# A change to a kernel

A Trainium2 kernel in raw Bass. Each change is traced through the code before it is run; then its result is given, and at the end why.

## The inputs

From the reference program:

~~~python
D_MODEL = 1024
BATCH = 1
SEQ = 512
DEPTH = 2
DEC_BATCH = 1
DEC_SEQ = 64
PAST_LEN = 512
CHUNK = 64
PLE_DIM = 256
HEAD_DIM = 64
NORM_EPS = 1e-6
NEG_BIG = -1e30
TINY = 1e-30
Q_BLOCK = 128
D_FF = 2816
MLA_HEADS = 6
MLA_Q_LORA = 256
MLA_KV_LORA = 128
MLA_NOPE = 64
MLA_ROPE = 32
MLA_V = 64
ROPE_BASE = 10000.0
SWA_HEADS = 6
SWA_KV_HEADS = 2
SWA_WINDOW = 128
SWA_WIN_CHUNKS = SWA_WINDOW // CHUNK
HG_HEADS = 4
HG_KEY = 64
HG_VAL = 64
MLA_IN = MLA_Q_LORA + MLA_KV_LORA + MLA_ROPE
SWA_IN = (SWA_HEADS + 2 * SWA_KV_HEADS) * HEAD_DIM
HG_IN = HG_HEADS * (2 * HG_KEY + 2 * HG_VAL)
D_IN = MLA_IN + SWA_IN + HG_IN
D_MIX = MLA_HEADS * MLA_V + SWA_HEADS * HEAD_DIM + HG_HEADS * HG_VAL
kernel_name = 'hybrid_mla_swa_hgrn2_streaming_step'
_drawn_inputs = setup_inputs
def setup_inputs(seed: int = 0) -> dict:
    key = jax.random.key(seed)
    ks = jax.random.split(key, 40)
    it = iter([ks[j] for j in range(40)])
    nrm = lambda shape, scale: jax.random.normal(next(it), shape, jnp.float32) * scale
    gain = lambda shape: 1.0 + 0.05 * jax.random.normal(next(it), shape, jnp.float32)
    return {
        'x_prompt': nrm((BATCH, SEQ, D_MODEL), 1.0),
        'x_sample': nrm((DEC_BATCH, DEC_SEQ, D_MODEL), 1.0),
        'p_prompt': nrm((DEPTH, BATCH, SEQ, PLE_DIM), 1.0),
        'p_sample': nrm((DEPTH, DEC_BATCH, DEC_SEQ, PLE_DIM), 1.0),
        'cache_mla_ckv': nrm((DEPTH, DEC_BATCH, PAST_LEN, MLA_KV_LORA), 1.0),
        'cache_mla_krope': nrm((DEPTH, DEC_BATCH, PAST_LEN, MLA_ROPE), 1.0),
        'cache_swa_k': nrm((DEPTH, DEC_BATCH, SWA_WINDOW, SWA_KV_HEADS, HEAD_DIM), 1.0),
        'cache_swa_v': nrm((DEPTH, DEC_BATCH, SWA_WINDOW, SWA_KV_HEADS, HEAD_DIM), 1.0),
        'state_hgrn': nrm((DEPTH, DEC_BATCH, HG_HEADS, HG_KEY, HG_VAL), 0.5),
        'ffn1_norm': gain((DEPTH, D_MODEL)),
        'ffn1_up': nrm((DEPTH, D_MODEL, 2 * D_FF), D_MODEL ** -0.5),
        'ffn1_down': nrm((DEPTH, D_FF, D_MODEL), D_FF ** -0.5),
        'mix_norm': gain((DEPTH, D_MODEL)),
        'w_in': nrm((DEPTH, D_MODEL, D_IN), D_MODEL ** -0.5),
        'mla_q_norm': gain((DEPTH, MLA_Q_LORA)),
        'mla_w_uq': nrm((DEPTH, MLA_Q_LORA, MLA_HEADS * (MLA_NOPE + MLA_ROPE)), MLA_Q_LORA ** -0.5),
        'mla_kv_norm': gain((DEPTH, MLA_KV_LORA)),
        'mla_w_ukv': nrm((DEPTH, MLA_KV_LORA, MLA_HEADS * (MLA_NOPE + MLA_V)), MLA_KV_LORA ** -0.5),
        'swa_sinks': nrm((DEPTH, SWA_HEADS), 0.5),
        'hg_lb_logits': nrm((DEPTH, HG_HEADS * HG_KEY), 0.5),
        'hg_out_norm': gain((DEPTH, HG_VAL)),
        'w_out': nrm((DEPTH, D_MIX, D_MODEL), D_MIX ** -0.5),
        'ffn2_norm': gain((DEPTH, D_MODEL)),
        'ffn2_up': nrm((DEPTH, D_MODEL, 2 * D_FF), D_MODEL ** -0.5),
        'ffn2_down': nrm((DEPTH, D_FF, D_MODEL), D_FF ** -0.5),
        'ple_norm': gain((DEPTH, D_MODEL)),
        'ple_gate': nrm((DEPTH, D_MODEL, D_MODEL), D_MODEL ** -0.5),
        'ple_proj': nrm((DEPTH, PLE_DIM, D_MODEL), PLE_DIM ** -0.5),
        'final_norm': gain((D_MODEL,)),
    }
def setup_inputs(seed=0):
    import zlib
    import numpy as np
    out = dict(_drawn_inputs(seed))
    spreads = {}
    factors = {'mla_q_norm': 8.0, 'swa_sinks': 8.0, 'hg_out_norm': 3.408, 'ple_norm': 4.861}
    for name, (base, spread) in spreads.items():
        noise = np.random.default_rng([zlib.crc32(name.encode()), seed]).standard_normal(out[name].shape)
        drawn = base * np.exp(spread * noise) if base else spread * noise
        out[name] = __import__('jax').numpy.asarray(drawn.astype(out[name].dtype))
    for name, factor in factors.items():
        out[name] = (out[name] * factor).astype(out[name].dtype)
    return out
~~~

## The kernel

This version passes the check below. Parts that the changes do not touch are left out, as marked.

~~~python
from contextlib import ExitStack
import numpy as np
import concourse.bass as bass
from concourse import mybir
F32 = mybir.dt.float32
F32R = mybir.dt.float32r
U8 = mybir.dt.uint8
ALU = mybir.AluOpType
ACT = mybir.ActivationFunctionType
AX = mybir.AxisListType
P = 128
DEPTH, D_MODEL, D_FF = 2, 1024, 2816
PROMPT, SAMPLE, PAST = 512, 64, 512
TOK = PROMPT + SAMPLE
HALF = TOK // 2
KD = D_MODEL // P
EPS, TINY = 1e-6, 1e-30
CHUNK_W = KD * P
FF_GROUPS = (8, 8, 6)
ROPE, NOPE = 32, 64
MLA_SCALE = (NOPE + ROPE) ** -0.5
SWA_SCALE = 64 ** -0.5
NEG = -1e30
FAR = 1e33
W_SLOTS, RAW_SLOTS, AHEAD = 4, 2, 3
# ... lines 26 to 41 left out
PAR = dict(mix=0, ffn2=8, ple=16, next=24, q_norm=32, kv_norm=34, hg_out=35, sink=36)
PAR_W = 42
# ... lines 44 to 53 left out
def plan():
    stored, items, uses, freed, raw = {}, {}, {}, [], {}
# ... lines 56 to 61 left out
        stored[name] = len(stored)
# ... lines 63 to 72 left out
        before = PARTS * PAIR_NO[f, g, q]
# ... lines 74 to 118 left out
DR, CH, US, FREED, RAW, AT_PLACE = plan()
N_DR, N_CH, N_PAIRS = len(DR), len(CH), len(PAIR_NO)
ITEM = {i: name for name, i in CH.items()}
PAD_US = -len(US) % 4
N_US = len(US) + PAD_US
# ... lines 124 to 162 left out
    def __init__(self, ctx, nc, name, per, seed=0):
        self.sem = ctx.enter_context(nc.semaphore(name))
        self.per, self.seed = per, seed
    def at(self, layer, count, more=0):
        return layer * self.per + (count + self.seed) + more
def hybrid_step(nc, x_t, p_t, w_all, uq, ukv, par_d, logits_d, cos_sin, ident_d, ones_d, head_ones_d, comb_d,
# ... lines 169 to 171 left out
    with ctx:
        base = -(-nc.sbuf_base // 64) * 64
        top = [base]
        def place(name, shape, dt=F32, at=None):
            size = int(np.prod(shape[1:])) * (1 if dt == U8 else 4)
            offset = top[0] if at is None else at
            if at is None:
                top[0] += -(-size // 32) * 32
            return nc.alloc_sbuf_tensor_at(name, shape, dt, offset=offset)
        T_BYTES = TOK * 4
        h = place("h", [P, KD, TOK])
        region = [top[0], top[0] + 2 * KD * T_BYTES]
        top[0] += 4 * KD * T_BYTES
        w_hi = place("w_hi", [P, W_SLOTS, CHUNK_W], F32R)
        w_lo = place("w_lo", [P, W_SLOTS, CHUNK_W], F32R)
# ... lines 187 to 189 left out
        par = place("par", [P, PAR_W])
# ... lines 191 to 198 left out
        eps = place("eps", [P, 1])
# ... lines 200 to 220 left out
        gate = place("gate", [P, 2, TOK], at=dense_at)
        val = place("val", [P, 2, TOK], at=dense_at + 2 * T_BYTES)
# ... lines 223 to 228 left out
        S = place("S", [P, 2, N_HG + 2, 64])
# ... lines 230 to 241 left out
        def arena(i):
# ... lines 243 to 253 left out
            m.tq = place(f"tq_{i}", [P, TOK], at=hid_at + 2 * T_BYTES)
            m.cq1_sq = place(f"cq1_sq_{i}", [P, TOK], at=hid_at)
            m.kr = place(f"kr_{i}", [P, TOK], at=hid_at + T_BYTES)
            m.c_root = place(f"c_root_{i}", [P, TOK], at=hid_at + 2 * T_BYTES)
            m.A = place(f"A_{i}", [P, 2, N_HG, 64], at=hid_at + 3 * T_BYTES)
            m.swvT = place(f"swvT_{i}", [P, TOK], at=hid_at + 5 * T_BYTES)
            m.eG = place(f"eG_{i}", [P, 2, TOK], at=hid_at + 6 * T_BYTES)
            m.lv_q = m.eG
            m.qG = place(f"qG_{i}", [P, 2, TOK], at=hid_lo_at)
            m.fx = place(f"fx_{i}", [P, 2, TOK], at=hid_lo_at + 2 * T_BYTES)
            m.lv_e = place(f"lv_e_{i}", [P, 2, TOK], at=hid_lo_at + 2 * T_BYTES)
            m.vT = place(f"vT_{i}", [P, 2, TOK], at=hid_lo_at + 4 * T_BYTES)
            m.kdT = place(f"kdT_{i}", [P, 2, N_HG, 64], at=hid_lo_at + 4 * T_BYTES)
            m.kd = place(f"kd_{i}", [P, 2, TOK], at=hid_lo_at + 6 * T_BYTES)
# ... lines 268 to 270 left out
            def over(name, shape):
                t = place(name, shape, at=off[0])
                off[0] += -(-int(np.prod(shape[1:])) * 4 // 32) * 32
                assert off[0] <= xg_at + 2 * KD * T_BYTES
                return t
            m.kT = over(f"kT_{i}", [P, 2, PROMPT + PAST + SAMPLE])
            m.qT = over(f"qT_{i}", [P, 2, TOK])
            m.prob = over(f"prob_{i}", [P, 2, 2, 512])
            m.probT = over(f"probT_{i}", [P, 2, 2, 512])
            m.scaled_id = over(f"scaled_id_{i}", [P, 2, 2, P])
            m.stat = over(f"stat_{i}", [P, 2, 8])
# ... lines 282 to 290 stand in the diff
            return 2 * (u % (2 if beside_hgrn(u) else 4))
        def beside_hgrn(u):
            return US["ckv"] <= u <= US["swq2"]
        def hg_bank(name):
            return 6 - 2 * (STEPS.index(name) % 2)
        def hg_flat(name):
# ... lines 297 to 307 left out
        def ev(name, per, seed=0):
            return Event(ctx, nc, name, per, seed)
# ... lines 310 to 319 left out
        made = ev("made", N_US, 8)
# ... lines 321 to 329 left out
        root_done = ev("root_done", 6)
        inverted = ev("inverted", 4)
        passed = ev("passed", 0)
        const_in = ev("const_in", 0)
        gain_in = ev("gain_in", 0)
        x_in = [ev(f"x_in{t}", 0) for t in range(KD)]
# ... lines 336 to 341 stand in the diff
        last_sq = ev("last_sq", 0)
        last_sum = ev("last_sum", 0)
        last_root = ev("last_root", 0)
        last_inv = ev("last_inv", 0)
        lb_step = ev("lb_step", 0)
        lb_exp = ev("lb_exp", 0)
# ... lines 348 to 402 left out
        h_emb = ev("h_emb", 8)
        y_done = ev("y_done", 0)
        token_half = (slice(0, HALF), slice(HALF, TOK))
        stored = ev("stored", 16 * 10)
# ... lines 407 to 469 left out
        def _(sp):
            m = arenas[0]
            def load(layer, name, wait=True):
                place, no = RAW[name]
                if no > 1 or layer:
                    sp.wait_ge(wlo_ready.sem, wlo_ready.at(layer - (no == 1), BEFORE[name] + 1))
                sp.dma_start(raw_home(name), w_all[layer * N_DR + DR[name]]).then_inc(raw_in[place].sem, 16)
            for name in ORDER[0:RAW_SLOTS]:
                load(0, name)
            for dst, src in ((ones[:, :], ones_d), (cs[:, :], cos_sin), (ident[:, :], ident_d),
                             (head_ones[:, :], head_ones_d), (comb[:, :, :], comb_d), (dist[:, :], dist_d),
                             (diag[:, :], diag_d), (lbl[:, :, :], logits_d)):
                sp.dma_start(dst, src).then_inc(const_in.sem, 16)
            for L, m in enumerate(arenas):
                inputs = DR["ffn1.2.up6"]
                for name in ORDER[0 if L else RAW_SLOTS:inputs]:
                    if name == "ffn1.0.down2":
                        sp.wait_ge(made.sem, made.at(L, US["ffn1.0.up8"] + 1))
                    load(L, name)
                sp.wait_ge(made.sem, made.at(L, US["ffn1.2.up0"] + 1))
                if L == 0:
                    sp.dma_start(mask_f[:, :, :], mask_d).then_inc(mask_in.sem, 16)
                sp.dma_start(par[:, :], par_d[L]).then_inc(layer_in.sem, 16)
                sp.dma_start(uq_w[:, :, :, :], uq[L]).then_inc(layer_in.sem, 16)
                sp.dma_start(ckv[:, PROMPT:PROMPT + PAST], ckv_c[L]).then_inc(layer_in.sem, 16)
                sp.dma_start(swk[:, PROMPT:PROMPT + 128], swk_c[L]).then_inc(layer_in.sem, 16)
                sp.dma_start(swv[:, 4, :], swv_c[L]).then_inc(layer_in.sem, 16)
                sp.dma_start(S[:, :, S_SAMPLE, :], hg_s[L]).then_inc(layer_in.sem, 16)
# ... lines 498 to 500 left out
                sp.wait_ge(made.sem, made.at(L, US["swq2"] + 1))
                for a in range(2):
                    sp.dma_start(m.kT[64:96, a, PROMPT:PROMPT + PAST], krope_c[L]).then_inc(late_in.sem, 16)
                sp.dma_start(m.kT[96:100, :, :], late_k_d).then_inc(late_in.sem, 16)
                sp.dma_start(m.qT[96:100, :, :], late_q_d).then_inc(late_in.sem, 16)
                sp.dma_start(m.ukv_w[:, :, :], ukv[L]).then_inc(late_in.sem, 16)
                sp.wait_ge(c_norm.sem, c_norm.at(L, 5))
                sp.dma_start(ckv_o[L, :, 0:PROMPT], ckv[:, 0:PROMPT]).then_inc(stored.sem, 16)
                sp.dma_start(ckv_o[L, :, PROMPT:TOK], ckv[:, PROMPT + PAST:]).then_inc(stored.sem, 16)
                sp.dma_start(krope_o[L], krs[64:96, :]).then_inc(stored.sem, 16)
                sp.wait_ge(drained.sem, drained.at(L, US["swq2"] + 1))
                sp.dma_start(swk_o[L, 0], swk[:, PROMPT - 128:PROMPT]).then_inc(stored.sem, 16)
                sp.dma_start(swk_o[L, 1], swk[:, PROMPT + 64:]).then_inc(stored.sem, 16)
                sp.dma_start(swv_o[L, 0], swv[:, 3, :]).then_inc(stored.sem, 16)
                sp.dma_start(swv_o[L, 1, 0:64], swv[64:128, 4, :]).then_inc(stored.sem, 16)
                sp.dma_start(swv_o[L, 1, 64:128], swv[0:64, 5, :]).then_inc(stored.sem, 16)
                sp.wait_ge(S_ready.sem, S_ready.at(L, S_ready.per))
                sp.dma_start(hg_o[L, 0], S[:, :, N_HG - 2, :]).then_inc(stored.sem, 16)
                sp.dma_start(hg_o[L, 1], S[:, :, S_SAMPLE + 1, :]).then_inc(stored.sem, 16)
                sp.wait_ge(stored.sem, stored.at(L, stored.per))
                by_itself(sp)
                for name in ORDER[n_mix:]:
                    if name == "ffn2.2.up6":
# ... lines 524 to 534 stand in the diff
            act.dma_start(par[:, :], par_d[DEPTH]).then_inc(gain_in.sem, 16)
            for t in range(KD):
                act.dma_start(h[:, t, :], x_t[:, t, :]).then_inc(x_in[t].sem, 16)
            def split_hi(layer, n):
                s, name = n % W_SLOTS, ITEM[n]
                at = pair_item(name)
                if at is None:
# ... lines 542 to 549 left out
                if n >= W_SLOTS or layer:
                    signal, count = FREED[(n - W_SLOTS) % N_CH]
                    signal = made if signal == "made" else part_made
                    act.wait_ge(signal.sem, signal.at(layer - (n < W_SLOTS), count))
                if at is None:
                    act.activation(w_hi[:, s, :], raw_home(name), ACT.Copy).then_inc(whi_ready.sem, 1)
                else:
                    count = len(ITEM_PARTS[i])
                    act.activation(item_slot(w_hi, n, count), item_raw(q, i), ACT.Copy).then_inc(whi_ready.sem, 1)
            def step(layer, n):
                if n + AHEAD < N_CH:
                    split_hi(layer, n + AHEAD)
                elif layer + 1 < DEPTH:
                    split_hi(layer + 1, n + AHEAD - N_CH)
            def root(layer, use, scale, out, k):
                act.wait_ge(made.sem, made.at(layer, US[use] + 1))
# ... lines 566 to 578 left out
            for t in range(KD):
                act.activation(sq8[:, t, :], h[:, t, :], ACT.Square).then_inc(x_sq.sem, 1)
# ... lines 581 to 583 left out
            def ffn(L, f):
                for g, pairs in enumerate(FF_GROUPS):
# ... lines 586 to 594 left out
                    for t in range(pairs):
# ... lines 596 to 608 left out
                        if not split:
                            act.activation(m.hid_hi[:, t, :], val[:, b, :], ACT.Copy).then_inc(hidhi_ready.sem, 1)
# ... lines 611 to 616 left out
                        if f == "ffn2" and g == 2 and t == 3:
                            act.wait_ge(p_in.sem, p_in.at(L, 16))
                            act.activation(p_hi[:, :, :], p_raw[:, :, :], ACT.Copy).then_inc(p_split.sem, 1)
# ... lines 620 to 627 left out
                    for t in range(KD):
                        step(L, CH[f"{f}.{g}.down{t}"])
                        act.wait_ge(drained.sem, drained.at(L, US[f"{f}.{g}.down{t}"] + 1))
                        if f == "ffn1" and t == 0:
                            act.wait_ge(layer_in.sem, layer_in.at(L, layer_in.per))
                        xg_split(t, PAR["mix"] if f == "ffn1" else PAR["ple"], m)
            def mixer_inputs(L):
                for name in W_IN:
# ... lines 636 to 638 left out
                    if name == "q0":
                        act.wait_ge(drained.sem, drained.at(L, US["f1"] + 1))
                        act.activation(m.fx[:, :, :], m.fx[:, :, :], ACT.Exp, scale=-1.0).then_inc(f_exp.sem, 1)
# ... lines 642 to 646 left out
                    if name == "i1":
                        act.wait_ge(G_ready.sem, G_ready.at(L, G_ready.per))
# ... lines 649 to 709 left out
            def softmax_exp(L, u):
# ... lines 711 to 716 left out
                for a in range(1 if v == 4 else 2):
                    if kind == "swa":
                        ins = act.activation(m.prob[:, b, a, 0:nk + 1], score[:, b, a, 0:nk + 1], ACT.Exp,
                                             bias=m.stat[:, b, 2 + a:3 + a], scale=SWA_SCALE,
# ... lines 721 to 723 left out
                    elif v < 4:
                        act.activation(m.prob[:, b, a, 0:nk], s_pair(x)[:, a, 0:nk], ACT.Exp,
                                       bias=m.stat[:, b, 2 + a:3 + a], scale=MLA_SCALE,
                                       accum_out=m.stat[:, b, 4 + a:5 + a]).then_inc(s_free[x % 2].sem, 1)
                    else:
                        act.activation(flat[:, 0:nk], s_flat(x)[:, 0:nk], ACT.Exp, bias=m.stat[:, b, 2:3],
                                       scale=MLA_SCALE, accum_out=m.stat[:, b, 4:5]).then_inc(s_free[x % 2].sem, 2)
# ... lines 731 to 742 left out
            def outputs(L, pair, part):
                cols = out_cols[part]
                act.wait_ge(pv_done.sem, pv_done.at(L, VARIANTS * pair + 4 + part))
                act.activation(m.out_raw[:, out_tile(pair), cols], out_flat[:, cols], ACT.Copy).then_inc(out_copied.sem, 1)
# ... lines 747 to 749 left out
            def attention(L):
# ... lines 751 to 755 left out
                for u in range(UNITS):
                    if u + 1 < UNITS:
                        copy_t(L, u + 1)
                    if u == MEAN_SQUARES:
                        for j in range(2):
                            x = X["M", j]
                            made_wait(act, L, x)
                            act.activation(halves(m.tmp[:, j, :]), s_pair(x)[:, :, 0:HALF], ACT.Sqrt,
                                           bias=eps[:, 0:1]).then_inc(s_free[x % 2].sem, 2)
# ... lines 765 to 772 left out
                    if u == 0:
                        act.wait_ge(O_out.sem, O_out.at(L, 4))
                        act.activation(m.tmp[:, 0:2, :], hk[:, :, :], ACT.Square).then_inc(O_sq.sem, 1)
                    if u == HEAD_HI:
                        act.wait_ge(O_norm.sem, O_norm.at(L, 6))
                        act.activation(m.hid_hi[:, 6:8, :], hk[:, :, :], ACT.Copy).then_inc(O_hi.sem, 1)
                outputs(L, PAIRS - 1, 1)
            for L, m in enumerate(arenas):
# ... lines 781 to 785 left out
                for t in range(KD):
                    step(L, CH[f"out{t}"])
                    act.wait_ge(drained.sem, drained.at(L, US[f"out{t}"] + 1))
                    xg_split(t, PAR["ffn2"], m)
                ffn(L, "ffn2")
                follows = L + 1 < DEPTH
                def handed_on(t):
                    act.wait_ge(h_emb.sem, h_emb.at(L, t + 1))
                    xg_split(t, PAR["next"], arenas[L + 1])
                for half in range(2):
                    step(L, CH[f"proj{half}"])
                    for t in range(4 * half, 4 * half + 4):
                        step(L, CH[f"gate{t}"])
                        if t == 0:
# ... lines 800 to 805 stand in the diff
                        act.activation(gate[:, t % 2, :], gate[:, t % 2, :], ACT.Sigmoid) \
# ... lines 807 to 819 stand in the diff
            dve.memset(eps[:, :], EPS).then_inc(drained.sem, 4)
            dve.memset(sink8[:, :], 0.0)
            dve.memset(lb[:, :], 0.0)
            dve.memset(zero[:, :], 0.0)
            def split_lo(layer, n):
                s, at = n % W_SLOTS, pair_item(ITEM[n])
                dve.wait_ge(whi_ready.sem, whi_ready.at(layer, n + 1))
                if at is None:
                    dve.tensor_tensor(w_lo[:, s, :], raw_home(ITEM[n]), w_hi[:, s, :].bitcast(F32),
                                      ALU.subtract).then_inc(wlo_ready.sem, 1)
                else:
                    _, _, q, i = at
                    count = len(ITEM_PARTS[i])
                    dve.tensor_tensor(item_slot(w_lo, n, count), item_raw(q, i),
                                      item_slot(w_hi, n, count).bitcast(F32), ALU.subtract).then_inc(wlo_ready.sem, 1)
            def step(layer, n):
                if n + AHEAD < N_CH:
                    split_lo(layer, n + AHEAD)
                elif layer + 1 < DEPTH:
                    split_lo(layer + 1, n + AHEAD - N_CH)
            def inverse(layer, use, roots, out, early=None):
                dve.wait_ge(root_done.sem, root_done.at(layer, roots))
                if early is None:
                    dve.reciprocal(out, out).then_inc(drained.sem, 1)
                    dve.wait_ge(drained.sem, drained.at(layer, US[use] + 1))
                else:
                    dve.reciprocal(out, out).then_inc(inverted.sem, 1)
                    dve.wait_ge(inverted.sem, inverted.at(layer, early))
            def scaled(layer, u, out, more=0):
                dve.wait_ge(made.sem, made.at(layer, u + 1, more * 4))
# ... lines 850 to 872 left out
            def limits():
# ... lines 874 to 883 left out
                dve.reciprocal(lbt[:, 3, :], lbt[:, 3, :]).then_inc(lb_step.sem, 1)
                dve.wait_ge(lb_step.sem, 5)
                dve.tensor_tensor(lbt[:, 1, :], lbt[:, 1, :], lbt[:, 3, :], ALU.mult).then_inc(lb_step.sem, 1)
                dve.tensor_tensor(lbt[:, 2, :], lbt[:, 2, :], lbt[:, 3, :], ALU.mult).then_inc(lb_step.sem, 1)
# ... lines 888 to 892 left out
            def add_product(L, f, g, q, j):
# ... lines 894 to 900 left out
                else:
                    dve.wait_ge(made.sem, made.at(L, v0 + 2 * q + 2))
# ... lines 903 to 913 left out
            def ffn(L, f):
                roots = 1 if f == "ffn1" else 5
                for g, pairs in enumerate(FF_GROUPS):
# ... lines 917 to 926 left out
                    for t in range(pairs):
# ... lines 928 to 947 left out
                        dve.tensor_tensor(to, halves(gated[:, b, :]), to, ALU.mult).then_inc(prod_done.sem, 1)
# ... lines 949 to 983 left out
                    for t in range(KD):
                        u = US[f"{f}.{g}.down{t}"]
                        step(L, CH[f"{f}.{g}.down{t}"])
                        dve.wait_ge(made.sem, made.at(L, u + 1))
                        dve.scalar_tensor_tensor(halves(h[:, t, :]), slot(u), 0.5, halves(h[:, t, :]),
                                                 ALU.mult, ALU.add).then_inc(drained.sem, 1)
# ... lines 990 to 1148 left out
            def products(L, n):
# ... lines 1150 to 1160 left out
                dve.tensor_tensor(part(m.lv_q[:, n % 2, :], True), part(hq[:, j, :], True), part(e, True),
                                  ALU.mult).then_inc(lv_qk.sem, 1)
                dve.tensor_tensor(part(m.lv_k[:, n % 2, :], False), part(hk[:, j, :], False), part(e, False),
                                  ALU.mult).then_inc(lv_qk.sem, 1)
# ... lines 1165 to 1184 left out
            def head_norm(L, u):
                flat = lambda t: t.rearrange("p a n -> p (a n)")
                if u in HEAD_NORM[0:4]:
# ... lines 1188 to 1190 left out
                    dve.reciprocal(part, part).then_inc(O_norm.sem, 1)
                if u == HEAD_NORM[4]:
                    dve.wait_ge(O_norm.sem, O_norm.at(L, 4))
                    dve.scalar_tensor_tensor(flat(hk[:, :, :]), flat(hk[:, :, :]),
                                             par[:, PAR["hg_out"]:PAR["hg_out"] + 1], flat(m.tmp[:, :, :]),
                                             ALU.mult, ALU.mult).then_inc(O_norm.sem, 1)
                if u == HEAD_NORM[5]:
                    dve.wait_ge(O_norm.sem, O_norm.at(L, 5))
                    dve.tensor_tensor(hk[:, :, :], hk[:, :, :], hg[:, :, :], ALU.mult).then_inc(O_norm.sem, 1)
# ... lines 1200 to 1217 left out
            def bias(L, u):
# ... lines 1219 to 1221 left out
                for a in range(2):
# ... lines 1223 to 1233 left out
                    dve.scalar_tensor_tensor(score[rows, b, at, 0:nk], dist[rows, k0:k0 + nk],
                                             -slope / SWA_SCALE, s_pair(x)[rows, a, 0:nk],
                                             ALU.mult, ALU.add).then_inc(s_free[x % 2].sem, 1)
            def bound(L, u):
# ... lines 1238 to 1248 left out
                dve.tensor_scalar(m.stat[:, b, 2:2 + n], m.stat[:, b, 0:n], -SWA_SCALE if kind == "swa" else -MLA_SCALE,
                                  None, ALU.mult).then_inc(bound_done.sem, 1)
            def invert(L, u):
# ... lines 1252 to 1255 left out
                dve.reciprocal(m.stat[:, b, 6:6 + n], m.stat[:, b, 4:4 + n]).then_inc(recip_done.sem, 1)
            def outputs(L, pair, part):
                cols = out_cols[part]
# ... lines 1259 to 1285 left out
            for L, m in enumerate(arenas):
# ... lines 1287 to 1291 left out
                for t in range(KD):
                    step(L, CH[f"out{t}"])
                    u = US[f"out{t}"]
                    dve.wait_ge(made.sem, made.at(L, u + 1))
                    dve.tensor_tensor(halves(h[:, t, :]), slot(u), halves(h[:, t, :]), ALU.add) \
                       .then_inc(drained.sem, 1)
                    if t:
                        xg_rest(L, t - 1, xhi_ready.at(L, 8 + t), PAR["ffn2"], m)
                xg_rest(L, KD - 1, xhi_ready.at(L, 16), PAR["ffn2"], m)
                ffn(L, "ffn2")
                follows = L + 1 < DEPTH
                for half in range(2):
                    step(L, CH[f"proj{half}"])
                    for t in range(4):
                        u = US[f"proj{half}.{t}"]
                        dve.wait_ge(made.sem, made.at(L, u + 1))
                        dve.tensor_copy(halves(pp[:, t, :]), slot(u)).then_inc(drained.sem, 1)
                    for t in range(4 * half, 4 * half + 4):
                        step(L, CH[f"gate{t}"])
                        u = US[f"gate{t}"]
                        if t == 0:
                            inverse(L, "ple.norm", 6, r[:, :], 4)
                        if t == KD - 1 and not follows:
                            continue
                        last = 1 if t == 0 else PAD_US if t == KD - 1 else 0
                        scaled(L, u, halves(gate[:, t % 2, :])).then_inc(drained.sem, 1 + last)
                        if t and follows:
                            xg_rest(L, t - 1, xhi_ready.at(L, 24 + t), PAR["next"], arenas[L + 1])
                        dve.wait_ge(sig_done.sem, sig_done.at(L, t + 1))
                        dve.tensor_tensor(val[:, t % 2, :], gate[:, t % 2, :], pp[:, t % 4, :], ALU.mult) \
                           .then_inc(emb_mul.sem, 1)
                        dve.wait_ge(emb_mul.sem, emb_mul.at(L, t + 1))
                        dve.tensor_tensor(h[:, t, :], h[:, t, :], val[:, t % 2, :], ALU.add) \
                           .then_inc(h_emb.sem, 1)
# ... lines 1326 to 1347 stand in the diff
        @block.gpsimd
        def _(pool):
            m = arenas[0]
            def square(t, sq_count, acc_count):
                if t == 0:
                    pool.tensor_tensor(acc[:, :], h[:, 0, :], h[:, 0, :], ALU.mult).then_inc(acc_done.sem, 1)
                    return
                pool.wait_ge(acc_done.sem, acc_count)
                pool.tensor_tensor(sq[:, :], h[:, t, :], h[:, t, :], ALU.mult).then_inc(sq_done.sem, 1)
                pool.wait_ge(sq_done.sem, sq_count)
                pool.tensor_tensor(acc[:, :], acc[:, :], sq[:, :], ALU.add).then_inc(acc_done.sem, 1)
            def squares(L, set_no, wait, norm, count=KD):
                for t in range(count):
                    wait(t)
                    if t == 0:
                        pool.wait_ge(made.sem, made.at(L, US[norm] + 1))
                    square(t, sq_done.at(L, 7 * set_no + t), acc_done.at(L, 8 * set_no + t))
            def scale_identity(L, u):
# ... lines 1366 to 1373 left out
                pool.tensor_tensor(m.scaled_id[:, b, 0:n, :], ident[:, :].unsqueeze(1).to_broadcast([P, n, P]),
                                   m.stat[:, b, 6:6 + n].unsqueeze(2).to_broadcast([P, n, P]), ALU.mult) \
                    .then_inc(id_ready.sem, 1)
            def combine_weights(L, f, g, q):
# ... lines 1378 to 1384 left out
                for no, (to, x, y, op, i) in enumerate(steps):
                    if q:
                        pool.wait_ge(wlo_ready.sem, wlo_ready.at(L, CH[f"{f}.{g}.pair{q - 1}.{i}"] + 1))
# ... lines 1388 to 1390 left out
            def combine_hidden(L, f, g, t):
# ... lines 1392 to 1399 left out
                pool.tensor_tensor(part(T3), keep[:, k, HALF:TOK], second, ALU.subtract).then_inc(t_done.sem, 1)
                pool.wait_ge(t_done.sem, t_done.at(L, done + 1))
                pool.tensor_tensor(part(T2), keep[:, k, 0:HALF], part(T3), ALU.subtract).then_inc(t_done.sem, 1)
# ... lines 1403 to 1412 left out
            for L, m in enumerate(arenas):
# ... lines 1414 to 1416 left out
                pool.wait_ge(made.sem, made.at(L, US["mix.norm"] + 1))
                pool.wait_ge(drained.sem, drained.at(L, US["ckv"] + 1))
                for lo, hi, to in ((0, PROMPT, 0), (PROMPT, TOK, PROMPT + PAST)):
                    c = ckv[:, to:to + hi - lo]
                    pool.tensor_tensor(acc[:, lo:hi], c, c, ALU.mult).then_inc(c_sq.sem, 1)
                for j, dst in enumerate((sq, m.cq1_sq)):
                    pool.wait_ge(drained.sem, drained.at(L, US[f"cq{j}"] + 1))
                    pool.tensor_tensor(dst[:, :], cq[:, j, :], cq[:, j, :], ALU.mult).then_inc(c_sq.sem, 1)
# ... lines 1425 to 1429 left out
                        .then_inc(k_placed.sem, 1)
                for u in range(UNITS):
                    scale_identity(L, u)
                squares(L, 1, lambda t: pool.wait_ge(drained.sem, drained.at(L, US[f"out{t}"] + 1)), "cq.norm")
                ffn(L, "ffn2")
                squares(L, 2, lambda t: pool.wait_ge(drained.sem, drained.at(L, US[f"ffn2.2.down{t}"] + 1)),
# ... lines 1436 to 1441 stand in the diff
            pe.sem_inc(made.sem, made.seed)
            for parity in range(2):
                pe.sem_inc(s_free[parity].sem, 2)
            def ready(layer, n, u, more=0):
                pe.wait_ge(wlo_ready.sem, wlo_ready.at(layer, n + 1, more * 4))
                free(layer, u, more)
# ... lines 1448 to 1450 left out
            def dense(n, u, src_hi, src_lo, kts, w_at=lambda k: k * P, wait=None):
                s = n % W_SLOTS
                for k in kts:
                    if wait is not None:
                        wait(k)
                    wh, wl = (w[:, s, w_at(k):w_at(k) + P] for w in (w_hi, w_lo))
                    for i, (w, m) in enumerate(((wh, src_hi), (wh, src_lo), (wl, src_hi))):
                        for c in range(2):
                            ins = pe.matmul(ps[:, bank(u) + c, 0:HALF], w, m[:, k, c * HALF:(c + 1) * HALF],
                                            start=(k == kts[0] and i == 0), stop=(k == kts[-1] and i == 2))
                return ins
            def down_pair(L, f, g, q):
                grp, v0 = split_group(f, g), US[f"{f}.{g}.down0"]
                n = CH[f"{f}.{g}.pair{q}.0"]
                for j, (_, item, weight, op, _) in enumerate(PRODUCTS):
                    i, s = OPS * q + j, (n + item) % W_SLOTS
# ... lines 1467 to 1473 left out
                    for k in range(4):
                        if q == 0:
                            pe.wait_ge(ops_ready.sem, ops_ready.at(L, ready_at + 2 * k))
                        wh, wl = (w[:, s, off + P * k:off + P * k + P] for w in (w_hi, w_lo))
                        for e, (w, x) in enumerate(((wh, m.ops_hi), (wh, ops_lo), (wl, m.ops_hi))):
                            ins = pe.matmul(ps[:, product_bank(v0, i), 0:HALF], w, x[:, op, k, :],
                                            start=(k == 0 and e == 0), stop=(k == 3 and e == 2))
# ... lines 1481 to 1486 stand in the diff
                if layer == 0 and use == "ffn1.norm":
                    pe.wait_ge(const_in.sem, 16 * 8)
                pe.wait_ge(acc_done.sem, acc_count)
                for c in range(2):
                    ins = pe.matmul(ps[:, bank(u) + c, 0:HALF], ones[:, :], acc[:, c * HALF:(c + 1) * HALF],
                                    start=True, stop=True)
                ins.then_inc(made.sem, 1)
# ... lines 1494 to 1496 left out
            def ffn(L, f):
                set_no = 0 if f == "ffn1" else 2
                for g, pairs in enumerate(FF_GROUPS):
                    c0, u0 = CH[f"{f}.{g}.up0"], US[f"{f}.{g}.up0"]
                    def four(i, c, u, first):
                        for q in range(4):
# ... lines 1503 to 1505 left out
                            dense(c + q, uq_, m.xg_hi, m.xg_lo, KT, wait=wait).then_inc(made.sem, 1)
# ... lines 1507 to 1520 left out
                    with pe.Fori(0, KD // 4) as i:
                        for q in range(4):
# ... lines 1523 to 1526 left out
                            dense(d0 + q, v0 + q, m.hid_hi, m.hid_lo, tuple(range(pairs)), wait=wait) \
                                .then_inc(made.sem, 1)
            def mixer_inputs(L):
                for name in W_IN:
# ... lines 1531 to 1537 left out
                    dense(n, u, m.xg_hi, m.xg_lo, KT, wait=wait).then_inc(made.sem, 1)
# ... lines 1539 to 1542 left out
                    if name == "swk":
# ... lines 1544 to 1549 left out
                        ins.then_inc(made.sem, 1)
                    if name == "swv":
                        small_sum(L, "cq.norm", [sq[:, :], m.cq1_sq[:, :]], ones[:, :], c_sq.at(L, 4))
                    if name == "g0":
# ... lines 1554 to 1557 left out
                        turn_blocks(m.swvT[:, :], bank(u)).then_inc(made.sem, 1)
# ... lines 1559 to 1565 left out
            def small_sum(L, use, srcs, lhs, count):
# ... lines 1567 to 1573 left out
                ins.then_inc(made.sem, 1)
# ... lines 1575 to 1609 left out
            def level(L, n, b0):
# ... lines 1611 to 1616 left out
                if n < 2:
                    pe.wait_ge(S_ready.sem, S_ready.at(L, S_ready.per))
# ... lines 1619 to 1670 left out
            def project(L, pr):
                if pr == 0:
                    pe.wait_ge(k_placed.sem, k_placed.at(L, 2))
                    pe.wait_ge(late_in.sem, late_in.at(L, late_in.per))
# ... lines 1675 to 1784 left out
            for L, m in enumerate(arenas):
# ... lines 1786 to 1796 left out
                for t in range(KD):
                    ready(L, CH[f"out{t}"], US[f"out{t}"])
                    dense(CH[f"out{t}"], US[f"out{t}"], m.hid_hi, m.hid_lo, mixed,
                          wait=split if t == 0 else None).then_inc(made.sem, 1)
                ffn(L, "ffn2")
                pe.wait_ge(p_ready.sem, p_ready.at(L, 1))
                for half in range(2):
                    n = CH[f"proj{half}"]
                    for t in range(4):
                        u = US[f"proj{half}.{t}"]
                        ready(L, n, u)
                        dense(n, u, p_hi, p_lo, (0, 1), lambda k, t=t: (2 * t + k) * P).then_inc(made.sem, 1)
                    for t in range(4 * half, 4 * half + 4):
# ... lines 1810 to 1815 stand in the diff
                            norm(L, "ple.norm", L * 32 + 32)
            L, b0 = DEPTH - 1, bank(SUM_SLOT)
            pe.wait_ge(drained.sem, drained.at(L, SUM_SLOT + 1))
            pe.wait_ge(acc_done.sem, acc_done.at(L, 8 * 3 + KD - 1))
            for c, cols in enumerate(token_half):
                pe.matmul(ps[:, b0 + c, 0:HALF], ones[:, :], acc[:, cols], start=True, stop=False)
            for c, cols in enumerate(token_half):
                pe.wait_ge(last_sq.sem, c + 1)
                pe.matmul(ps[:, b0 + c, 0:HALF], ones[:, :], val[:, 0, cols], start=False, stop=True) \
# ... lines 1825 to 1827 left out
def _weights(a):
    out = np.zeros((DEPTH * N_DR, P, CHUNK_W), np.float32)
    for i in range(DEPTH):
        def put(name, block):
            out[i * N_DR + DR[name], :, :block.shape[1]] = block
        for f in ("ffn1", "ffn2"):
            up, down = a[f + "_up"][i], a[f + "_down"][i]
            j = 0
            for g, pairs in enumerate(FF_GROUPS):
# ... lines 1837 to 1851 left out
        cols = {"ckv": w[:, 256:384], "kr": np.concatenate([kr, swapped, kr, swapped], axis=1),
# ... lines 1853 to 1905 left out
def kernel(**inputs):
# ... lines 1907 to 1910 left out
        both = np.concatenate([prompt, sample], axis=0).T
        return both.reshape(-1, P, TOK).transpose(1, 0, 2)
    par = np.zeros((DEPTH + 1, P, PAR_W), np.float32)
# ... lines 1914 to 1966 left out
~~~

## The check

Each version is built for the chip and then run in the instruction-level simulator with its race detector on. The run must end, and the outputs must be finite and agree with the reference within bounds. A version can fail by a data race, a semaphore race, a deadlock, NaN or inf, wrong values, a read of memory that it has not written, or a refusal by the build. The simulator fills memory that was never written with NaN and refuses most reads of bytes that still belong to an earlier tile. The race detector takes semaphore waits and drains, with what follows from them, as order. Queue order serves between TensorE's matmuls and transposes, except in the row-tile case below; on another engine it does not order a compute instruction's write after an earlier compute instruction's read, whatever the distance. It also counts as data races, when nothing orders them, two engines on one PSUM bank and 32-partition quadrant, reads included; two matmuls from different row tiles of one tiling mode into one bank and quadrant; and two Pool instructions in which different Q7 cores both read or both write the same 16 partitions, the cores being counted from each operand's start partition. A wait on an engine's compute instruction covers its earlier compute instructions. Most reads of SBUF or PSUM bytes last written under another tensor's name are refused, padding included.

## Change 1, to the kernel above

~~~diff
--- before.py
+++ after.py
@@ -282,9 +282,11 @@
             m.ukv_w = over(f"ukv_w_{i}", [P, 3, 256])
             return m
         arenas = [arena(i) for i in range(DEPTH)]
+        hg_gain = place("hg_gain", [P, 4, TOK], at=region[0] + KD * T_BYTES)
         sq8 = place("sq8", [P, KD, TOK], at=region[1] + KD * T_BYTES)
         ps = ctx.enter_context(nc.psum_tensor("ps", [P, 8, 512], F32))
         SUM_SLOT = US["gate5"]
+        POOL_TILES = (4, 2)
         def slot(u):
             return ps[:, bank(u):bank(u) + 2, 0:HALF]
         def bank(u):
@@ -336,6 +338,9 @@
         x_sq = ev("x_sq", 0)
         x_add = ev("x_add", 0)
         last_gate = ev("last_gate", 0)
+        first_half = ev("first_half", 0)
+        gained = ev("gained", 0)
+        y_pool = ev("y_pool", 0)
         last_sig = ev("last_sig", 0)
         last_mul = ev("last_mul", 0)
         last_h = ev("last_h", 0)
@@ -524,11 +529,15 @@
                         sp.wait_ge(made.sem, made.at(L, US["ffn2.2.up0"] + 1))
                         sp.dma_start(p_raw[:, :, :], p_t[L]).then_inc(p_in.sem, 16)
                     load(L, name)
-            for c in range(2):
-                for t in range(KD):
-                    sp.wait_ge(y_done.sem, KD * c + t + 1)
-                    sp.dma_start(y_t[:, t, token_half[c]], m.y[:, t, token_half[c]]).then_inc(stored.sem, 16)
-            sp.wait_ge(stored.sem, DEPTH * stored.per + 16 * 2 * KD)
+            for c, mine in enumerate(POOL_TILES):
+                made_y = sum(KD - n for n in POOL_TILES[:c])
+                for t in range(mine, KD, 2):
+                    sp.wait_ge(y_done.sem, made_y + t - mine + 2)
+                    sp.dma_start(y_t[:, t:t + 2, token_half[c]], m.y[:, t:t + 2, token_half[c]]).then_inc(stored.sem, 16)
+                for t in range(0, mine, 2):
+                    sp.wait_ge(y_pool.sem, sum(POOL_TILES[:c]) + t + 2)
+                    sp.dma_start(y_t[:, t:t + 2, token_half[c]], m.y[:, t:t + 2, token_half[c]]).then_inc(stored.sem, 16)
+            sp.wait_ge(stored.sem, DEPTH * stored.per + 16 * KD)
         @block.scalar
         def _(act):
             m = arenas[0]
@@ -800,6 +809,10 @@
                             root(L, "ple.norm", 1.0, r[:, :], 0)
                         if t and follows:
                             handed_on(t - 1)
+                        if 0 < t <= 4 and not follows:
+                            act.wait_ge(h_emb.sem, h_emb.at(L, t))
+                            act.activation(hg_gain[:, t - 1, :], h[:, t - 1, :], ACT.Copy,
+                                           scale=par[:, PAR["next"] + t - 1:PAR["next"] + t]).then_inc(gained.sem, 1)
                         if t == KD - 1 and not follows:
                             continue
                         act.wait_ge(drained.sem, drained.at(L, US[f"gate{t}"] + 1))
@@ -807,13 +820,22 @@
                            .then_inc(sig_done.sem, 1)
                 if follows:
                     handed_on(KD - 1)
-            for c, cols in enumerate(token_half):
+            def last_sigmoid(c):
                 act.wait_ge(last_gate.sem, c + 1)
-                act.activation(gate[:, 1, cols], gate[:, 1, cols], ACT.Sigmoid).then_inc(last_sig.sem, 1)
-            for c, cols in enumerate(token_half):
+                act.activation(gate[:, 1, token_half[c]], gate[:, 1, token_half[c]], ACT.Sigmoid).then_inc(last_sig.sem, 1)
+            def last_square(c):
+                act.wait_ge(last_h.sem, c + 1)
+                act.activation(val[:, 0, token_half[c]], h[:, KD - 1, token_half[c]], ACT.Square).then_inc(last_sq.sem, 1)
+            def last_sqrt(c):
                 act.wait_ge(last_sum.sem, c + 1)
-                act.activation(r[:, cols], slot(SUM_SLOT)[:, c, :], ACT.Sqrt, bias=eps[:, 0:1]) \
+                act.activation(r[:, token_half[c]], slot(SUM_SLOT)[:, c, :], ACT.Sqrt, bias=eps[:, 0:1]) \
                    .then_inc(last_root.sem, 1)
+            last_sigmoid(0)
+            last_square(0)
+            last_sigmoid(1)
+            last_sqrt(0)
+            last_square(1)
+            last_sqrt(1)
         @block.vector
         def _(dve):
             m = arenas[0]
@@ -1326,22 +1348,22 @@
                 if follows:
                     xg_rest(L, KD - 1, xhi_ready.at(L, 32), PAR["next"], arenas[L + 1])
             t, u = KD - 1, US[f"gate{KD - 1}"]
-            dve.wait_ge(made.sem, made.at(DEPTH - 1, u + 1))
             for c, cols in enumerate(token_half):
+                if c == 0:
+                    dve.wait_ge(first_half.sem, 1)
+                else:
+                    dve.wait_ge(made.sem, made.at(DEPTH - 1, u + 1))
                 dve.tensor_tensor(gate[:, 1, cols], slot(u)[:, c, :], r[:, cols], ALU.mult).then_inc(last_gate.sem, 1)
-            for c, cols in enumerate(token_half):
                 dve.wait_ge(last_sig.sem, c + 1)
                 dve.tensor_tensor(val[:, 1, cols], gate[:, 1, cols], pp[:, t % 4, cols], ALU.mult) \
                    .then_inc(last_mul.sem, 1)
                 dve.wait_ge(last_mul.sem, c + 1)
                 dve.tensor_tensor(h[:, t, cols], h[:, t, cols], val[:, 1, cols], ALU.add).then_inc(last_h.sem, 1)
-                dve.wait_ge(last_h.sem, c + 1)
-                dve.tensor_tensor(val[:, 0, cols], h[:, t, cols], h[:, t, cols], ALU.mult).then_inc(last_sq.sem, 1)
             for c, cols in enumerate(token_half):
                 dve.wait_ge(last_root.sem, c + 1)
                 dve.reciprocal(r[:, cols], r[:, cols]).then_inc(last_inv.sem, 1)
                 dve.wait_ge(last_inv.sem, c + 1)
-                for t in range(KD):
+                for t in range(POOL_TILES[c], KD):
                     dve.scalar_tensor_tensor(m.y[:, t, cols], h[:, t, cols],
                                              par[:, PAR["next"] + t:PAR["next"] + t + 1],
                                              r[:, cols], ALU.mult, ALU.mult).then_inc(y_done.sem, 1)
@@ -1436,6 +1458,11 @@
                         "ffn2.norm")
                 squares(L, 3, lambda t: pool.wait_ge(h_emb.sem, h_emb.at(L, t + 1)), "ple.norm",
                         KD if L + 1 < DEPTH else KD - 1)
+            pool.wait_ge(gained.sem, 4)
+            for c, cols in enumerate(token_half):
+                pool.wait_ge(last_inv.sem, c + 1)
+                for t in range(POOL_TILES[c]):
+                    pool.tensor_tensor(m.y[:, t, cols], hg_gain[:, t, cols], r[:, cols], ALU.mult).then_inc(y_pool.sem, 1)
         @block.tensor
         def _(pe):
             m = arenas[0]
@@ -1481,6 +1508,17 @@
                     if j < PARTS:
                         ins.then_inc(part_made.sem, 1)
                 ins.then_inc(made.sem, 2)
+            def by_token_half(n, u):
+                s = n % W_SLOTS
+                for c in range(2):
+                    for k in range(KD):
+                        wh, wl = (w[:, s, k * P:k * P + P] for w in (w_hi, w_lo))
+                        for i, (w, x) in enumerate(((wh, m.xg_hi), (wh, m.xg_lo), (wl, m.xg_hi))):
+                            ins = pe.matmul(ps[:, bank(u) + c, 0:HALF], w, x[:, k, c * HALF:(c + 1) * HALF],
+                                            start=(k == 0 and i == 0), stop=(k == KD - 1 and i == 2))
+                    if c == 0:
+                        ins.then_inc(first_half.sem, 1)
+                ins.then_inc(made.sem, 1 + PAD_US)
             def norm(layer, use, acc_count):
                 u = US[use]
                 free(layer, u)
@@ -1810,6 +1848,9 @@
                         u = US[f"gate{t}"]
                         ready(L, CH[f"gate{t}"], u)
                         last = PAD_US if t == KD - 1 else 0
+                        if t == KD - 1 and L == DEPTH - 1:
+                            by_token_half(CH[f"gate{t}"], u)
+                            continue
                         dense(CH[f"gate{t}"], u, m.xg_hi, m.xg_lo, KT,
                               wait=xg_wait(L * 32 + 25) if t == 0 else None).then_inc(made.sem, 1 + last)
                         if t == 0:
~~~

### Trace

1. The hunks, in order.
   - `hg_gain` [P,4,TOK] is placed at `region[0] + KD * T_BYTES`, and `POOL_TILES = (4, 2)` is added.
   - Three new semaphores: `first_half`, `gained`, `y_pool`.
   - The SP output DMAs become pairs of tiles with new counts.
   - ScalarE gains a Copy of `h` times gain into `hg_gain` at gate steps 1 to 4 of the last layer.
   - ScalarE's tail becomes sigmoid 0, square 0, sigmoid 1, sqrt 0, square 1, sqrt 1; the squares move here from VectorE.
   - VectorE's tail takes gate 7 by halves, loses the squares and the `last_h` wait, and starts its `y` loop at `POOL_TILES[c]`.
   - Pool gains a tail that writes `m.y`.
   - PE gains `by_token_half` for the last gate tile.

2. Where is `hg_gain`? `T_BYTES` is 2304, so it takes 9216 bytes from 18432 into `region[0]`; a region is 36864 bytes. Does layer 1 still use those bytes? `handed_on` writes `arenas[L + 1]`'s xg while layer 0's gates read `m.xg_hi`, so the two xg areas differ. The overlay `sq8`, in `region[1]`, is used as layer 0 begins, which points to layer 0's xg in `region[0]` and layer 1's in `region[1]`. On that layout `hg_gain` lies over layer 1's low hidden half. The placement lines of xg, `hid_at` and `m.y` are left out. On the printed evidence the place is free of xg.

3. Are older accesses to the place finished? The first Copy is at t = 1 and waits `h_emb.at(L, 1)`. VectorE posts that after it has waited for gate 0 and the ple.norm sum, all after the ffn2 down matmuls on PE. The Trainium skill's TensorE page has MATMULs start and complete in program order, so the hidden operands have been read. All four tiles are written under the name `hg_gain` before Pool reads them, since `pool.wait_ge(gained.sem, 4)` comes first.

4. Can the new `h_emb` wait hang? At t = 1 ScalarE has issued `step` for gate 1 and the sigmoid of gate 0. VectorE's h_emb 1 needs sig_done 1, which is issued. At t = 4, in half 1, it needs h_emb 4 from VectorE's t = 3, which precedes VectorE's `step` for proj1. Layer 0's `handed_on(t - 1)` makes the same wait at the same point in the queue, so weight splitting sees no new order. Tiles 0 to 3 of `h` are final by then. `par` was covered for ScalarE by its `layer_in` wait in ffn1, and column next + t - 1 lies within 24 to 27. Out and in are fp32 SBUF, with a [P,1] scale.

5. `by_token_half`: c = 0 runs 8 × 3 matmuls into `bank(u)`, start at k = 0, i = 0 and stop at k = 7, i = 2; then `first_half` goes to 1. c = 1 does the same in `bank(u) + 1`, and `made` gets 1 + PAD_US, the old amount. Does VectorE share a bank with PE? It reads `slot(u)[:, 0, :]` in the first bank while PE writes the second, and it waits `made` before reading the second. `ready` stays before the `continue`, and the skipped `if t == 0` concerns another t. `m` is the loop's current arena at the call, hence arena 1, while the inner names are `w, x`.

6. The sum slot is gate 5's bank pair. Gate units two apart differ by 4 banks under `2 * (u % 4)` if they are consecutive, so gate 7's reader does not meet it. ScalarE's sqrt 0 reads b0 after last_sum 1, and PE's write for c = 1 goes to b0 + 1: another bank. The two start matmuls on `acc` precede both in PE order.

7. The tail as a cycle of waits: VectorE posts last_gate 1; ScalarE sigmoid 0 posts last_sig 1; VectorE multiplies, adds, posts last_h 1, then waits `made` and posts last_gate 2. ScalarE square 0 needs last_h 1 and posts last_sq 1; PE posts last_sum 1. Sigmoid 1 needs last_gate 2, which does not depend on square 0. Sqrt 0 needs last_sum 1. Square 1 needs last_h 2, reached after last_sig 2. Sqrt 1 follows. Every wait points back to something already issued, and PE's acc_done wait depends on Pool's seven squares, which precede Pool's `gained` wait. No cycle.

8. Does sqrt 0 overwrite `r` too early? It writes columns 0 to 287. VectorE's reader of those columns was the first gate multiply; sigmoid 1, earlier in ScalarE's queue, already waited for last_gate 2, which covers it. Sqrt 1 writes 288 to 575, whose reader is the last_gate 2 instruction itself. Neither write is early.

9. `val[:, 0, cols]` is now written by ScalarE. Its former reader is VectorE's tile 6 add, earlier than last_h 1, and a wait on an engine's compute instruction covers its earlier compute instructions. `val[:, 1, cols]` is rewritten after tile 5's add; the emb_mul wait of tile 6 lies between them. `gate[:, 1]` was last read by tile 5's multiply, waited for through emb_mul 6.

10. The removed `dve.wait_ge(last_h.sem, c + 1)` guarded `h[:, 7, cols]` for the square. VectorE reads that tile again in the `y` loop, and the Trainium skill's VectorE page warns that the DRAIN does not make same-engine read-after-write safe. Is there a path? last_root c+1 follows last_sum c+1, then last_sq c+1, then ScalarE's own wait on last_h c+1. The order survives through other engines, for both halves.

11. Output counts: VectorE posts 4 for c = 0 and 6 for c = 1, total 10. SP waits 2, 4 for tiles 4 and 6, then `4 + t - 2 + 2`, which is 6, 8, 10 for t = 2, 4, 6. Pool posts 4 + 2; SP waits 2, 4, then 6. DMAs: 2 + 2 + 3 + 1 = 8, matching `16 * KD`. Each of `y_done` and `y_pool` has one incrementing engine, and SP waits for the second tile of each pair.

12. Pool's operands: `hg_gain`, `r` and `m.y` are all SBUF fp32, so there is no PSUM access. It waits last_inv c+1, posted by the reciprocal on those columns; later `r` writes touch the other half. VectorE and Pool write disjoint tiles of `y`, and the formula (h·gain)·r is the old product.

13. Weighing: counts, bank use and waits close on the printed lines. The riskiest new access is ScalarE's write into `hg_gain` over recycled region bytes, closed by `act.wait_ge(h_emb.sem, h_emb.at(L, t))`; what remains open is the unprinted placement of `m.y` and its neighbours. The forecast is a pass.

Verdict before the run: it passes the check (chance of passing: 86 in 100).

### Result

The version passed the check. It also gave the right result on a Trainium2 chip.

## Why change 1 passed

A near version failed with a data race:

~~~text
PsumBankConflict: PSUM bank conflict (core 0): Activation READ(ps) and the earlier DVE READ(ps) both use PSUM bank 6, partitions 0-31, and nothing orders them: the earlier instruction is DVE instruction #1983 and engine Activation is only synchronized with DVE instructions through #1979.
[cut]
~~~

From that version to this one:

~~~diff
--- before.py
+++ after.py
@@ -287,5 +287,4 @@
         ps = ctx.enter_context(nc.psum_tensor("ps", [P, 8, 512], F32))
         SUM_SLOT = US["gate5"]
-        ROOT_SLOT = US["gate6"]
         POOL_TILES = (4, 2)
         def slot(u):
@@ -341,5 +340,4 @@
         last_gate = ev("last_gate", 0)
         first_half = ev("first_half", 0)
-        last_r = ev("last_r", 0)
         gained = ev("gained", 0)
         y_pool = ev("y_pool", 0)
@@ -833,7 +831,4 @@
                 act.activation(r[:, token_half[c]], slot(SUM_SLOT)[:, c, :], ACT.Sqrt, bias=eps[:, 0:1]) \
                    .then_inc(last_root.sem, 1)
-            def last_copy(c):
-                act.wait_ge(last_inv.sem, c + 1)
-                act.activation(r[:, token_half[c]], slot(ROOT_SLOT)[:, c, :], ACT.Copy).then_inc(last_r.sem, 1)
             last_sigmoid(0)
             last_square(0)
@@ -842,6 +837,4 @@
             last_square(1)
             last_sqrt(1)
-            last_copy(0)
-            last_copy(1)
         @block.vector
         def _(dve):
@@ -1369,10 +1362,10 @@
             for c, cols in enumerate(token_half):
                 dve.wait_ge(last_root.sem, c + 1)
-                dve.reciprocal(slot(ROOT_SLOT)[:, c, :], r[:, cols]).then_inc(last_inv.sem, 1)
+                dve.reciprocal(r[:, cols], r[:, cols]).then_inc(last_inv.sem, 1)
                 dve.wait_ge(last_inv.sem, c + 1)
                 for t in range(POOL_TILES[c], KD):
                     dve.scalar_tensor_tensor(m.y[:, t, cols], h[:, t, cols],
                                              par[:, PAR["next"] + t:PAR["next"] + t + 1],
-                                             slot(ROOT_SLOT)[:, c, :], ALU.mult, ALU.mult).then_inc(y_done.sem, 1)
+                                             r[:, cols], ALU.mult, ALU.mult).then_inc(y_done.sem, 1)
         @block.gpsimd
         def _(pool):
@@ -1468,5 +1461,5 @@
             pool.wait_ge(gained.sem, 4)
             for c, cols in enumerate(token_half):
-                pool.wait_ge(last_r.sem, c + 1)
+                pool.wait_ge(last_inv.sem, c + 1)
                 for t in range(POOL_TILES[c]):
                     pool.tensor_tensor(m.y[:, t, cols], hg_gain[:, t, cols], r[:, cols], ALU.mult).then_inc(y_pool.sem, 1)
~~~

The easiest place to break was sharing the last reciprocal between VectorE and Pool. Pool cannot reach PSUM, so its copy must be in SBUF. This version keeps one copy there: `dve.reciprocal(r[:, cols], r[:, cols])`, read by VectorE's `y` loop and, after `pool.wait_ge(last_inv.sem, c + 1)`, by Pool. Both only read `r`, in SBUF, where the bank rule does not apply.

The near version wrote the reciprocal to `slot(ROOT_SLOT)[:, c, :]`. VectorE's loop read it there while ScalarE's `last_copy(c)` read it too, for Pool. `last_copy` waited only for `last_inv`, the reciprocal, and not for the loop's later reads. The message matches: an Activation READ of `ps` against DVE READ #1983, with Activation synchronized only through #1979. #1979 is likely the reciprocal. The pair is likely `last_copy(0)` and a `y` instruction of c = 0: the printed bank formula gives even starts, so bank 6 is the c = 0 half.

The deciding rule is in the check and the PSUM skill page: two engines in one bank and quadrant conflict, reads included. That page measured ScalarE-read with VectorE-read colliding on trn2; the near version on a chip is not run.

ScalarE's remaining tail read of PSUM, the sqrt, is in the sum slot. VectorE's `last_root` wait keeps the reciprocal after it.

The trace in hindsight. The forecast was right. Step 12 decided the point that the near version got wrong: `r` is SBUF, Pool waits for `last_inv`, and later writes touch the other half. Steps 8 and 10 closed the in-place reuse of `r` and the lost `last_h` wait, and step 11's counts recompute: 4 + 6 from VectorE, 4 + 2 from Pool, 8 DMAs. Step 2 rested on a guess about the left-out placement of xg and the hidden area, and step 6 on consecutive gate units. The pass settles, for this program, that `hg_gain` and `m.y` overlap nothing live and that the gate 7 and sum slots do not conflict; the chip's right result agrees.

To carry over. When a result in PSUM gets a second reader on another engine, check that something orders it against the first engine's later reads of the same bank and quadrant, one way or the other, and not only after the write; reads alone conflict by bank and quadrant.
